# State-space scan and differential attention block with blockwise output projection

A Trainium2 kernel in Tile, and a series of changes to it. Each change is traced through the code, then its result is given.

The kernel normalizes eight 128-row tiles of `x`, transposes them into the high and low parts `uh` and `ul`, and projects the blocks of `w_blocks` on TensorE with three matmuls per contraction step. `ssd_group` runs twice over eight chunks of the state-space scan, and `attend` then runs eight heads in two halves of four steps each; `ssd_group` and `gate` leave transposed results in the DRAM tiles `tt_d`. While `attend` runs, `next_sums` advances twelve generators (eight `sums_t`, four `sums_s`) that store block sums of `w_out` and of `tt_d` in `t_d` and `s3_d`. Seven calls of `product` form the output projection from these sums and further loads of `w_out` and `tt_d`, and `end_row` and `finish` apply the final norm and store the rows. SBUF tiles rotate through a fixed number of slots per tag, dependencies between accesses order the engines, and `dma_next` chains the late loads in issue order.

## The inputs

The reference program's inputs, by name, type and shape:

~~~text
x: float32 [1, 1024, 1024]
norm_gain: float32 [1, 1024]
w_in: float32 [1, 1024, 6672]
conv_w: float32 [1, 4, 1536]
conv_b: float32 [1, 1536]
dt_bias: float32 [1, 16]
a_log: float32 [1, 16]
d_skip: float32 [1, 16]
ssd_norm_gain: float32 [1, 1024]
lambda_q1: float32 [1, 64]
lambda_k1: float32 [1, 64]
lambda_q2: float32 [1, 64]
lambda_k2: float32 [1, 64]
subln_gain: float32 [1, 128]
w_out: float32 [1, 2048, 1024]
final_norm_gain: float32 [1024]
~~~

## The kernel

This version passes the check below.

~~~python
from contextlib import ExitStack
import concourse.bass as bass
import concourse.tile as tile
from concourse import mybir
from concourse._compat import with_exitstack
from concourse.masks import make_identity
F32 = mybir.dt.float32
F32R = mybir.dt.float32r
BF16 = mybir.dt.bfloat16
AF = mybir.ActivationFunctionType
ALU = mybir.AluOpType
AX = mybir.AxisListType
P = 128
S = 1024
D = 1024
NT = S // P
ND = D // P
HALF = 512
EPS = 1e-5
HEADS = 8
DT_COLS = slice(2560, 2576)
B_Z, B_XBC, B_Q, B_K, B_V, B_ZA = 0, 8, 20, 28, 36, 44
N_ROWS = 77
MASKED = -1.0e30
LAMBDA_INIT = 0.8 - 0.6
LN_1024 = 6.931471805599453
SQ_MAX = 3.4028234663852886e38 * 2.0**-24
O_MAX = 1.9e19
@with_exitstack
def kernel_body(
    ctx: ExitStack,
    tc: tile.TileContext,
    x: bass.AP,
    w_blocks: bass.AP,
    w_dt: bass.AP,
    w_out: bass.AP,
    rows: bass.AP,
    vectors: bass.AP,
    out: bass.AP,
):
    nc = tc.nc
    V, A, G, T = nc.vector, nc.scalar, nc.gpsimd, nc.tensor
    dma = nc.sync.dma_start
    const = ctx.enter_context(tc.tile_pool(name="const", bufs=1))
    big = ctx.enter_context(tc.tile_pool(name="big", bufs=1))
    sm = ctx.enter_context(tc.tile_pool(name="sm", bufs=4))
    psum = ctx.enter_context(tc.tile_pool(name="psum", bufs=1, space=bass.MemoryType.PSUM))
    dram = ctx.enter_context(tc.tile_pool(name="dram", bufs=1, space=bass.MemoryType.DRAM))
    def big_tile(tag, bufs, shape, dt=F32, name=None):
        return big.tile(shape, dt, tag=tag, bufs=bufs, name=name or tag)
    def tA(shape, dt=F32, name="tA"):
        return big_tile("A", 4, shape, dt, name)
    def tB(shape, dt=F32, name="tB"):
        return big_tile("B", 3, shape, dt, name)
    def tG(shape, dt=F32, name="tG"):
        return big_tile("G", 13, shape, dt, name)
    def tH(shape, dt=F32, name="tH"):
        return big_tile("H", 5, shape, dt, name)
    def tK(shape, dt=F32, name="tK"):
        return big_tile("K", 4, shape, dt, name)
    def tRaw(name="raw"):
        return big_tile("raw", 2, [P, ND, P], F32, name)
    def ps_mm():
        return psum.tile([P, HALF], F32, tag="mm", bufs=2, name="mm")
    ps_pool = [None]
    def ps_s():
        return ps_pool[0].tile([P, S], F32, tag="S", bufs=2, name="S")
    def ps_1():
        return ps_pool[0].tile([P, HALF], F32, tag="S1", bufs=4, name="S1")
    def ps_t():
        return psum.tile([P, HALF], F32, tag="tp", bufs=1, name="tp")
    def ps_o():
        return psum.tile([P, HALF], F32, tag="o", bufs=1, name="o")
    def bcast(ap, n):
        return bass.AP(ap.tensor, ap.offset, [[0, P], [1, n]])
    xf = x.flatten_outer_dims()
    of = out.flatten_outer_dims()
    w_out2 = w_out.flatten_outer_dims()
    tt_d = {
        (k0, k1): [dram.tile([k1 - k0, P, HALF], F32, name=f"tt_d{k0}_{n}") for n in range(2)]
        for k0, k1 in ((0, 4), (4, 8), (8, 12), (12, 15), (15, 16))
    }
    def tt_of(k, t):
        (k0, _), tiles = next((ks, v) for ks, v in tt_d.items() if ks[0] <= k < ks[1])
        return tiles[t // 4], k - k0
    acs_d = dram.tile([P, P], F32, name="acs_d")
    def load_raw(blocks, name):
        raws = []
        for n, b in enumerate(blocks):
            raw = tRaw(f"raw_{name}{n}")
            dma(raw, w_blocks[b])
            raws.append(raw)
        return raws
    ident = const.tile([P, P], F32, name="ident")
    make_identity(nc, ident)
    x_t = [tG([P, D], name=f"x{t}") for t in range(NT)]
    for t in range(4):
        dma(x_t[t], xf[t * P : (t + 1) * P, :])
    prow = tK([P, P], name="prow")
    V.memset(prow[64:128, :], 0.0)
    dma(prow[0:N_ROWS, :], rows)
    wdt_raw = tK([P, ND, 16], name="wdt_raw")
    dma(wdt_raw, w_dt)
    raw_z0 = load_raw((B_Z, B_Z + 1), "z00")
    raw_bc0 = [tA([P, ND, P], name=f"raw_bc0{n}") for n in range(2)]
    for n, raw in enumerate(raw_bc0):
        dma(raw, w_blocks[B_XBC + 8 + 2 * n])
    for t in range(4, NT):
        dma(x_t[t], xf[t * P : (t + 1) * P, :])
    vecs = const.tile([P, 3, 16], F32, name="vecs")
    dma(vecs, bass.AP(vectors.tensor, vectors.offset, [[0, P], [16, 3], [1, 16]]))
    lams = tK([P, 6, 64], name="lams")
    dma(lams[:, 0:4, :], bass.AP(vectors.tensor, vectors.offset + 48, [[0, P], [64, 4], [1, 64]]))
    half_pow = const.tile([P, 8], F32, name="half_pow")
    V.memset(half_pow, -0.5)
    junk = const.tile([P, P], BF16, name="junk")
    pp = ps_o()
    T.transpose(pp[:, :P], prow, ident)
    cwb = const.tile([P, 60], F32, name="cwb")
    ng = const.tile([P, 8], F32, name="ng")
    A.activation(ng, pp[:, 60:68], AF.Copy)
    A.activation(cwb, pp[:, 0:60], AF.Copy, scale=0.5)
    sg = const.tile([P, 8], F32, name="sg")
    A.activation(sg, pp[:, 68:76], AF.Copy, scale=0.5)
    g8 = const.tile([P, 1], F32, name="g8")
    A.activation(g8, pp[:, 76:77], AF.Copy, scale=0.5 * (1.0 - LAMBDA_INIT))
    ps_pool[0] = tc.tile_pool(name="psum_ssd", bufs=1, space=bass.MemoryType.PSUM)
    phase = ExitStack()
    ps_pool[0] = phase.enter_context(ps_pool[0])
    uh = [big_tile("u", 4, [P, ND, HALF], F32R, f"uh{n}") for n in range(2)]
    ul = [big_tile("u", 4, [P, ND, HALF], F32R, f"ul{n}") for n in range(2)]
    def rsqrt_mean(ss, n, scale, name):
        m = sm.tile([P, n], F32, tag=f"ms{n}", name=f"m_{name}")
        G.tensor_scalar(m, ss, scale, EPS, ALU.mult, ALU.add)
        r = sm.tile([P, n], F32, tag=f"rs{n}", name=f"r_{name}")
        G.tensor_tensor(r, m, half_pow[:, :n], ALU.pow)
        return r
    for half in range(2):
        for t in range(4 * half, 4 * half + 4):
            ss = sm.tile([P, 1], F32, tag="ss1", name=f"ssx{t}")
            A.activation(tH([P, D], BF16, "sqx"), x_t[t], AF.Square, accum_out=ss)
            r = rsqrt_mean(ss, 1, 1.0 / D, f"x{t}")
            V.tensor_scalar(x_t[t], x_t[t], r, None, ALU.mult)
        for d in range(ND):
            pt = ps_t() if d == 4 else ps_o() if d == 5 else ps_1()
            for t in range(4):
                T.transpose(pt[:, t * P : (t + 1) * P], x_t[4 * half + t][:, d * P : (d + 1) * P], ident)
            A.activation(uh[half][:, d, :], pt, AF.Copy, scale=ng[:, d : d + 1])
            V.scalar_tensor_tensor(
                ul[half][:, d, :], pt, ng[:, d : d + 1], uh[half][:, d, :].bitcast(F32), op0=ALU.mult, op1=ALU.subtract
            )
    def load_w(b0, b1, name, raws=None):
        hi = big_tile("whi", 2, [P, ND, 2 * P], F32R, f"hi_{name}")
        lo = big_tile("wlo", 2, [P, ND, 2 * P], F32R, f"lo_{name}")
        for n, raw in enumerate(raws or load_raw((b0, b1), name)):
            cut = slice(n * P, (n + 1) * P)
            A.activation(hi[:, :, cut], raw, AF.Copy)
            V.tensor_tensor(lo[:, :, cut], raw, hi[:, :, cut].bitcast(F32), ALU.subtract)
        return hi, lo
    def proj_ch(w, n, half, ps):
        hi, lo = w
        cut = slice(n * P, (n + 1) * P)
        for d in range(ND):
            T.matmul(ps, hi[:, d, cut], uh[half][:, d, :], start=(d == 0), stop=False)
            T.matmul(ps, hi[:, d, cut], ul[half][:, d, :], start=False, stop=False)
            T.matmul(ps, lo[:, d, cut], uh[half][:, d, :], start=False, stop=(d == ND - 1))
    def proj_tok(w, t, ps):
        hi, lo = w
        half, cut = t // 4, slice((t % 4) * P, (t % 4 + 1) * P)
        for d in range(ND):
            T.matmul(ps, uh[half][:, d, cut], hi[:, d, :], start=(d == 0), stop=False)
            T.matmul(ps, uh[half][:, d, cut], lo[:, d, :], start=False, stop=False)
            T.matmul(ps, ul[half][:, d, cut], hi[:, d, :], start=False, stop=(d == ND - 1))
    tri = const.tile([P, P], F32, name="tri")
    G.memset(tri, 1.0)
    G.affine_select(
        out=tri, in_=tri, compare_op=ALU.is_ge, fill=0.0, base=0, pattern=[[1, P]], channel_multiplier=-1
    )
    nega = const.tile([P, 16], F32, name="nega")
    A.activation(nega, vecs[:, 1, :], AF.Exp)
    V.tensor_scalar(nega, nega, -1.0, None, ALU.mult)
    def const_tile(name):
        return const.tile([P, NT, 16], F32, name=name)
    def heads_bc(ap):
        return ap.unsqueeze(1).to_broadcast([P, NT, 16])
    dts, acs, ea, dec, cd = (const_tile(n) for n in ("dts", "acs", "ea", "dec", "cd"))
    def flat(ap):
        return ap.rearrange("p t h -> p (t h)")
    dtmp = tH([P, 4, NT, 16], name="dtmp")
    dtv, dta, dtb, dtc = (dtmp[:, n] for n in range(4))
    def find_dt():
        V.scalar_tensor_tensor(dta, dtv, -1.0, dtv, op0=ALU.mult, op1=ALU.min)
        A.activation(dta, dta, AF.Exp)
        V.tensor_scalar(dtb, dta, 2.0, None, ALU.add)
        V.reciprocal(dtb, dtb)
        V.tensor_tensor(dta, dta, dtb, ALU.mult)
        V.tensor_tensor(dtb, dta, dta, ALU.mult)
        V.tensor_scalar(dtc, dtb, 1.0 / 17.0, None, ALU.mult)
        for k in range(7, 0, -1):
            V.scalar_tensor_tensor(dtc, dtc, 1.0 / (2 * k + 1), dtb, op0=ALU.add, op1=ALU.mult)
        V.scalar_tensor_tensor(dtc, dtc, 1.0, dta, op0=ALU.add, op1=ALU.mult)
        V.tensor_scalar(dtv, dtv, 0.0, None, ALU.max)
        V.scalar_tensor_tensor(dts, dtc, 2.0, dtv, op0=ALU.mult, op1=ALU.add)
        V.tensor_tensor(dta, dts, heads_bc(nega), ALU.mult)
        ones = tK([P, P], name="ones")
        V.memset(ones, 1.0)
        pac = ps_1()
        T.matmul(pac[:, 0:P], tri, dta.rearrange("p t h -> p (t h)"), start=True, stop=True)
        T.matmul(pac[:, P : 2 * P], ones, dta.rearrange("p t h -> p (t h)"), start=True, stop=True)
        V.tensor_copy(flat(acs), pac[:, 0:P])
        V.tensor_tensor(flat(dec), pac[:, P : 2 * P], flat(acs), ALU.subtract)
        A.activation(flat(dec), flat(dec), AF.Exp)
        V.tensor_tensor(dec, dec, dts, ALU.mult)
        A.activation(flat(ea), flat(acs), AF.Exp)
        A.activation(flat(cd), pac[:, P : 2 * P], AF.Exp)
        pat = ps_1()
        T.transpose(pat[:, :P], flat(acs), ident)
        acsT = tH([P, P], name="acsT")
        V.tensor_copy(acsT, pat[:, :P])
        dma(acs_d, acsT)
    def conv_proj(w, n, j, half, raw, acc):
        ps = ps_mm()
        proj_ch(w, n, half, ps)
        cut = slice(half * HALF, (half + 1) * HALF)
        A.activation(raw[:, cut], ps, AF.Copy)
        A.activation(acc[:, cut], ps, AF.Identity, bias=cwb[:, 48 + j : 49 + j], scale=cwb[:, 36 + j : 37 + j])
    def conv_taps(j, raw, acc):
        for k in range(1, 4):
            c = 12 * (3 - k) + j
            V.scalar_tensor_tensor(
                acc[:, k:S], raw[:, 0 : S - k], cwb[:, c : c + 1], acc[:, k:S], op0=ALU.mult, op1=ALU.add
            )
        res = tG([P, S], name=f"cv{j}")
        A.activation(raw, acc, AF.Tanh)
        V.scalar_tensor_tensor(res, raw, 1.0, acc, op0=ALU.add, op1=ALU.mult)
        return res
    def conv(w, n, j):
        raw, acc = tB([P, S], name=f"cr{j}"), tB([P, S], name=f"ca{j}")
        for half in range(2):
            conv_proj(w, n, j, half, raw, acc)
        return conv_taps(j, raw, acc)
    def conv_first(w):
        two = [(make([P, S], name=f"cr{j}"), make([P, S], name=f"ca{j}")) for j, make in ((8, tB), (10, tA))]
        for half in range(2):
            for n in range(2):
                conv_proj(w, n, 8 + 2 * n, half, *two[n])
        return [conv_taps(8 + 2 * n, *two[n]) for n in range(2)]
    def h8(ap):
        return ap.unsqueeze(2).to_broadcast([P, 8, 64])
    def v8(ap):
        return ap.rearrange("p (h c) -> p h c", h=8)
    def proj_gate(w, q, z):
        ps = ps_mm()
        for b in range(2):
            proj_tok(w, 2 * q + b, ps[:, b * 256 : (b + 1) * 256])
        psv = ps.rearrange("p (b c) -> p b c", b=2)
        A.activation(z, psv, AF.Tanh, scale=0.5)
        V.scalar_tensor_tensor(z, z, 1.0, psv, op0=ALU.add, op1=ALU.mult)
    def proj_gate_half(w, half, name):
        z = tG([P, 4, 256], name=name)
        for a in range(2):
            proj_gate(w, 2 * half + a, z[:, 2 * a : 2 * a + 2, :])
        return z
    D3 = [(0, 3), (3, 6), (6, 8)]
    NZ = 2 * P + 16
    w_z0 = []
    for d0, d1 in D3:
        hi, lo = (tG([P, d1 - d0, NZ], F32R, f"wz_{n}{d0}") for n in ("hi", "lo"))
        for n, raw in enumerate(raw_z0 + [wdt_raw]):
            cut = slice(n * P, min(NZ, (n + 1) * P))
            if n == 1:
                V.tensor_copy(hi[:, :, cut], raw[:, d0:d1, :])
            else:
                A.activation(hi[:, :, cut], raw[:, d0:d1, :], AF.Copy)
            G.tensor_tensor(lo[:, :, cut], raw[:, d0:d1, :], hi[:, :, cut].bitcast(F32), ALU.subtract)
        w_z0 += [(hi[:, d, :], lo[:, d, :]) for d in range(d1 - d0)]
    def proj_first(half):
        z = tG([P, 4, 256], name=f"z00{half}")
        for t in range(4):
            ps = ps_mm()[:, :NZ]
            cut = slice(t * P, (t + 1) * P)
            for d in range(ND):
                hi, lo = w_z0[d]
                T.matmul(ps, uh[half][:, d, cut], hi, start=(d == 0), stop=False)
                T.matmul(ps, uh[half][:, d, cut], lo, start=False, stop=False)
                T.matmul(ps, ul[half][:, d, cut], hi, start=False, stop=(d == ND - 1))
            A.activation(z[:, t, :], ps[:, :256], AF.Tanh, scale=0.5)
            V.scalar_tensor_tensor(z[:, t, :], z[:, t, :], 1.0, ps[:, :256], op0=ALU.add, op1=ALU.mult)
            V.tensor_tensor(dtv[:, 4 * half + t, :], ps[:, 256:NZ], vecs[:, 0, :], ALU.add)
        return z
    def ssd_group(g):
        hs = slice(8 * g, 8 * g + 8)
        w = load_w(B_XBC + 8 + g, B_XBC + 10 + g, f"bc{g}", raw_bc0 if g == 0 else None)
        if g == 0:
            bT, cT = conv_first(w)
        else:
            bT, cT = conv(w, 0, 8 + g), conv(w, 1, 10 + g)
        b_s = tG([P, NT, P], name=f"b_s{g}")
        cbm = tG([P, NT, P], name=f"cbm{g}")
        for q in range(2):
            pt, po = ps_t(), ps_o()
            for t in range(4):
                cut, cc = slice(t * P, (t + 1) * P), slice((4 * q + t) * P, (4 * q + t + 1) * P)
                T.transpose(pt[:, cut], bT[:, cc], ident)
                T.matmul(po[:, cut], bT[:, cc], cT[:, cc], start=True, stop=True)
            A.activation(b_s[:, 4 * q : 4 * q + 4, :], pt.rearrange("p (t c) -> p t c", t=4), AF.Copy)
            V.tensor_tensor(
                cbm[:, 4 * q : 4 * q + 4, :],
                po.rearrange("p (t c) -> p t c", t=4),
                tri.unsqueeze(1).to_broadcast([P, 4, P]),
                ALU.mult,
            )
        xsT = []
        for k in range(2):
            w = load_w(B_XBC + 4 * g + 2 * k, B_XBC + 4 * g + 2 * k + 1, f"xs{g}{k}")
            for n in range(2):
                xsT.append(conv(w, n, 4 * g + 2 * k + n))
        if g == 0:
            z0 = z_first
        else:
            zw = load_w(B_Z + 4 * g, B_Z + 4 * g + 1, f"z{g}0")
            z0 = [proj_gate_half(zw, half, f"z{g}0{half}") for half in range(2)]
        zw = load_w(B_Z + 4 * g + 2, B_Z + 4 * g + 3, f"z{g}1")
        z1 = {}
        def gate_tok(t, y):
            if t in (0, 2):
                pair = tK([P, 2, 256], name=f"z{g}1{t}")
                proj_gate(zw, t // 2, pair)
                z1.update({t + k: pair[:, k, :] for k in range(2)})
            for k, z in enumerate((z0[t // 4][:, t % 4, :], z1[t])):
                cut = slice(k * 256, (k + 1) * 256)
                V.tensor_tensor(y[:, cut], y[:, cut], z, ALU.mult)
            ss = sm.tile([P, 1], F32, tag="ss1", name=f"ssy{g}{t}")
            tT = tH([P, 4, P], name=f"tT{g}{t}")
            A.activation(tT.rearrange("p k c -> p (k c)"), y, AF.Square, accum_out=ss)
            r = rsqrt_mean(ss, 1, 1.0 / (4 * HALF), f"y{g}{t}")
            A.activation(y, y, AF.Copy, scale=r)
            po = ps_o()
            for k in range(4):
                T.transpose(po[:, k * P : (k + 1) * P], y[:, k * P : (k + 1) * P], ident)
            for k in range(4):
                A.activation(
                    tT[:, k, :], po[:, k * P : (k + 1) * P], AF.Copy, scale=sg[:, 4 * g + k : 4 * g + k + 1]
                )
            td = tt_of(4 * g, t)[0]
            dma(td[:, :, (t % 4) * P : (t % 4 + 1) * P].rearrange("k p s -> p k s"), tT)
        st = None
        for t in range(NT):
            tc_ = slice(t * P, (t + 1) * P)
            m = tA([P, 8, P], name=f"m{g}{t}")
            row = (t * 16 + 8 * g) * P
            dma(m, bass.AP(acs_d.tensor, acs_d.offset + row, [[0, P], [P, 8], [1, P]]))
            for h in range(8):
                A.activation(
                    m[:, h, :], m[:, h, :], AF.Relu, bias=acs[:, t, 8 * g + h : 8 * g + h + 1], scale=-1.0
                )
            A.activation(m, m, AF.Exp, scale=-1.0)
            V.tensor_tensor(m, m, cbm[:, t, :].unsqueeze(1).to_broadcast([P, 8, P]), ALU.mult)
            pt = ps_t()
            for k in range(4):
                T.transpose(pt[:, k * P : (k + 1) * P], xsT[k][:, tc_], ident)
            xx = tA([P, 2, HALF], name=f"xx{g}{t}")
            V.tensor_tensor(v8(xx[:, 0, :]), v8(pt), h8(dts[:, t, hs]), ALU.mult)
            y = tH([P, HALF], name=f"y{g}{t}")
            V.tensor_tensor(v8(y), v8(pt), h8(vecs[:, 2, hs]), ALU.mult)
            pyd = ps_1()
            for h in range(8):
                T.matmul(
                    pyd[:, h * 64 : (h + 1) * 64],
                    m[:, h, :],
                    xx[:, 0, h * 64 : (h + 1) * 64],
                    start=True,
                    stop=True,
                )
            if t > 0:
                pyo = ps_1()
                T.matmul(pyo, cT[:, tc_], st, start=True, stop=True)
            if t < NT - 1:
                V.tensor_tensor(v8(xx[:, 1, :]), v8(pt), h8(dec[:, t, hs]), ALU.mult)
                pst = ps_1()
                T.matmul(pst, b_s[:, t, :], xx[:, 1, :], start=True, stop=True)
                st_new = tK([P, HALF], name=f"st{g}{t}")
                if t == 0:
                    A.activation(st_new, pst, AF.Copy)
                else:
                    G.tensor_tensor(v8(st_new), v8(st), h8(cd[:, t, hs]), ALU.mult)
                    V.tensor_tensor(st_new, st_new, pst, ALU.add)
            V.tensor_tensor(y, y, pyd, ALU.add)
            if t > 0:
                tmp = tH([P, HALF], name=f"yo{g}{t}")
                V.tensor_tensor(v8(tmp), v8(pyo), h8(ea[:, t, hs]), ALU.mult)
                G.tensor_tensor(y, y, tmp, ALU.add)
            if t < NT - 1:
                st = st_new
            if t == 3:
                z1_late = proj_gate_half(zw, 1, f"z{g}11")
                z1.update({4 + k: z1_late[:, k, :] for k in range(4)})
            if t > 0:
                gate_tok(t - 1, y_last)
            y_last = y
        gate_tok(NT - 1, y_last)
    z_first = [proj_first(half) for half in range(2)]
    find_dt()
    for g in range(2):
        ssd_group(g)
    phase.close()
    ps_pool[0] = ctx.enter_context(tc.tile_pool(name="psum_att", bufs=1, space=bass.MemoryType.PSUM))
    dist = tG([P, S], name="dist")
    G.iota(dist, pattern=[[1, S]], base=-(S - P), channel_multiplier=-1, allow_small_or_imprecise_dtypes=True)
    G.affine_select(
        out=dist, in_=dist, compare_op=ALU.is_ge, fill=MASKED, base=S - P, pattern=[[-1, S]], channel_multiplier=1
    )
    V.tensor_tensor(lams[:, 4:6, :], lams[:, 0:2, :], lams[:, 2:4, :], ALU.mult)
    ls = const.tile([P, 2], F32, name="ls")
    V.tensor_reduce(ls, lams[:, 4:6, :], AX.X, ALU.add)
    A.activation(ls, ls, AF.Exp)
    neglam = const.tile([P, 1], F32, name="neglam")
    V.tensor_tensor(neglam, ls[:, 1:2], ls[:, 0:1], ALU.subtract)
    V.tensor_scalar(neglam, neglam, -LAMBDA_INIT, None, ALU.add)
    def proj_qk(h):
        w = load_w(B_Q + h, B_K + h, f"qk{h}")
        scale = 0.125 * 2.0 ** (h + 1)
        qs, ks = [], []
        for half in range(2):
            pq = ps_mm()
            proj_ch(w, 0, half, pq)
            qm = [tG([P, 2, HALF], F32R, name=f"q{h}{half}{m}") for m in range(2)]
            for m in range(2):
                rows, other = slice(64 * m, 64 * m + 64), slice(64 - 64 * m, 128 - 64 * m)
                A.activation(qm[m][rows, 0, :], pq[rows, :], AF.Copy, scale=scale)
                V.scalar_tensor_tensor(
                    qm[m][rows, 1, :], pq[rows, :], scale, qm[m][rows, 0, :].bitcast(F32), op0=ALU.mult, op1=ALU.subtract
                )
                dma(qm[m][other, :, :].bitcast(F32), qm[m][rows, :, :].bitcast(F32))
            pk = ps_mm()
            proj_ch(w, 1, half, pk)
            kk = tG([P, 2, HALF], F32R, name=f"k{h}{half}")
            for m in range(2):
                rows, other = slice(64 * m, 64 * m + 64), slice(64 - 64 * m, 128 - 64 * m)
                A.activation(kk[rows, m, :], pk[rows, :], AF.Copy)
                V.tensor_tensor(kk[other, m, :], pk[rows, :], kk[rows, m, :].bitcast(F32), ALU.subtract)
            qs.append(qm)
            ks.append(kk)
        return qs, ks
    def proj_v(p):
        w = load_w(B_V + 2 * p, B_V + 2 * p + 1, f"v{p}")
        vs = []
        for half in range(2):
            v = tG([P, 4, 256], name=f"v{p}{half}")
            for a in range(2):
                ps = ps_mm()
                for b in range(2):
                    proj_tok(w, 4 * half + 2 * a + b, ps[:, b * 256 : (b + 1) * 256])
                A.activation(v[:, 2 * a : 2 * a + 2, :], ps.rearrange("p (b c) -> p b c", b=2), AF.Copy)
            vs.append(v)
        return vs
    def attend(h, half, qkc, vs):
        qs, ks = qkc
        slope = 2.0 ** -(h + 1)
        vcut = slice((h % 2) * P, (h % 2 + 1) * P)
        po = ps_o()
        sums = sm.tile([P, 2, 4], F32, tag="sums", name=f"sums{h}{half}")
        for ii in range(4):
            i = 4 * half + ii
            n = (i + 1) * P
            qcut = slice(ii * P, (ii + 1) * P)
            small = sm.tile([P, 6], F32, tag="small", name=f"small{h}{i}")
            mx, nb, c = small[:, 0:2], small[:, 2:4], small[:, 4:6]
            sb = []
            pss = [ps_s(), ps_s()]
            for kh in range(half + 1):
                width = HALF if kh < half else max(256, n - kh * HALF)
                os = [ps[:, kh * HALF : kh * HALF + width] for ps in pss]
                for m in range(2):
                    for part in range(2):
                        T.matmul(
                            os[m], qs[half][m][:, part, qcut], ks[kh][:, m, :width], start=(part == 0), stop=(part == 1)
                        )
            for m in range(2):
                ps = pss[m]
                s = tA([P, S], name=f"s{h}{i}{m}")
                V.tensor_tensor_reduce(
                    out=s[:, :n],
                    in0=ps[:, :n],
                    in1=dist[:, S - n : S],
                    op0=ALU.add,
                    op1=ALU.max,
                    scale=1.0,
                    scalar=-3.0e38,
                    accum_out=mx[:, m : m + 1],
                )
                V.tensor_scalar(
                    nb[:, m : m + 1],
                    mx[:, m : m + 1],
                    -slope,
                    -LN_1024 if m == 0 else 0.0,
                    ALU.mult,
                    ALU.add,
                )
                A.activation(
                    s[:, :n],
                    s[:, :n],
                    AF.Exp,
                    bias=nb[:, m : m + 1],
                    scale=slope,
                    accum_out=sums[:, m, ii : ii + 1],
                )
                sb.append(s)
            V.reciprocal(c[:, 0:1], sums[:, 1, ii : ii + 1])
            V.scalar_tensor_tensor(
                c[:, 1:2], sums[:, 0, ii : ii + 1], c[:, 0:1], neglam, op0=ALU.mult, op1=ALU.mult
            )
            V.scalar_tensor_tensor(
                sb[0][:, :n], sb[1][:, :n], c[:, 1:2], sb[0][:, :n], op0=ALU.mult, op1=ALU.add
            )
            wT = tB([P, NT, P], name=f"wT{h}{i}")
            for b0 in range(0, i + 1, 4):
                nb_ = min(4, i + 1 - b0)
                pt = ps_t()
                for b in range(nb_):
                    T.transpose(
                        pt[:, b * P : (b + 1) * P], sb[0][:, (b0 + b) * P : (b0 + b + 1) * P], ident
                    )
                A.activation(
                    wT[:, b0 : b0 + nb_, :], pt[:, : nb_ * P].rearrange("p (b c) -> p b c", c=P), AF.Copy
                )
            for kb in range(i + 1):
                T.matmul(
                    po[:, qcut], wT[:, kb, :], vs[kb // 4][:, kb % 4, vcut], start=(kb == 0), stop=(kb == i)
                )
            yield None
        oc = tH([P, HALF], name=f"oc{h}{half}")
        V.tensor_scalar(oc, po, O_MAX, -O_MAX, ALU.min, ALU.max)
        ss = sm.tile([P, 4], F32, tag="ss4", name=f"sso{h}{half}")
        for ii in range(4):
            A.activation(
                junk[:, :P],
                oc[:, ii * P : (ii + 1) * P],
                AF.Square,
                scale=2.0**-12,
                accum_out=ss[:, ii : ii + 1],
            )
        inv = sm.tile([P, 4], F32, tag="inv", name=f"inv{h}{half}")
        V.reciprocal(inv, sums[:, 0, :])
        V.scalar_tensor_tensor(ss, ss, 2.0 * SQ_MAX, inv, op0=ALU.min, op1=ALU.mult)
        V.tensor_tensor(ss, ss, inv, ALU.mult)
        keep = sm.tile([P, 4], F32, tag="keep", name=f"keep{h}{half}")
        V.scalar_tensor_tensor(keep, ss, SQ_MAX, inv, op0=ALU.is_lt, op1=ALU.mult)
        V.tensor_scalar(ss, ss, SQ_MAX, None, ALU.min)
        r = rsqrt_mean(ss, 4, 2.0**24 / P, f"o{h}{half}")
        V.tensor_tensor(r, r, keep, ALU.mult)
        yield oc, r
    def gate(h, half, normed, z):
        vcut = slice((h % 2) * P, (h % 2 + 1) * P)
        oc, r = normed
        tt = tH([P, HALF], name=f"t{h}{half}")
        for ii in range(4):
            cut = slice(ii * P, (ii + 1) * P)
            V.scalar_tensor_tensor(
                tt[:, cut], oc[:, cut], r[:, ii : ii + 1], z[:, ii, vcut], op0=ALU.mult, op1=ALU.mult
            )
        pt = ps_t()
        for ii in range(4):
            cut = slice(ii * P, (ii + 1) * P)
            T.transpose(pt[:, cut], tt[:, cut], ident)
        tT = tH([P, HALF], name=f"tTa{h}{half}")
        A.activation(tT, pt, AF.Copy, scale=g8)
        td, k = tt_of(8 + h, 4 * half)
        A.dma_start(td[k], tT)
        if h == HEADS - 1 and half == 1:
            with tc.issue_after(s2_found):
                for q in range(2):
                    cut = slice(q * 256, (q + 1) * 256)
                    V.scalar_tensor_tensor(
                        s2[q, 4][:, 3, :], pt[:, cut], g8, s3_last[0][:, cut], op0=ALU.mult, op1=ALU.subtract
                    )
    NB = 8
    t_d = {n: dram.tile([NB, P, HALF], F32, name=f"t_d{n}") for n in (1, 2, 3, 4)}
    s3_d = dram.tile([NB, P, HALF], F32, name="s3_d")
    def w_quarter(kh, nh):
        src = w_out2[kh * D : (kh + 1) * D, nh * HALF : (nh + 1) * HALF]
        return src.rearrange("(a p) c -> a p c", p=P)
    def pin(ins):
        return tc.keep_in_program_order(ins)
    def sums_t(k):
        b11, b12, b21, b22 = (tK([P, HALF], name=f"b{i}{j}{k}") for i in range(1, 3) for j in range(1, 3))
        for raw, i, j in ((b22, 1, 1), (b12, 0, 1), (b11, 0, 0), (b21, 1, 0)):
            pin(dma(raw, w_quarter(i, j)[k]))
        yield
        pin(V.tensor_tensor(b12, b22, b12, ALU.subtract))
        dma(t_d[3][k], b12)
        V.tensor_tensor(b11, b12, b11, ALU.add)
        dma(t_d[2][k], b11)
        V.tensor_tensor(b21, b21, b11, ALU.subtract)
        dma(t_d[4][k], b21)
        V.tensor_tensor(b22, b22, b11, ALU.subtract)
        dma(t_d[1][k], b22)
        yield
    def sums_s(k):
        a11, a21 = ([tK([P, HALF], name=f"a{i}1{k + n}") for n in range(2)] for i in range(1, 3))
        for half, raws in enumerate((a11, a21)):
            for n, raw in enumerate(raws):
                td, j = tt_of(k + n, 4 * half)
                pin(dma(raw, td[j]))
        yield
        pin(V.tensor_tensor(a11[0], a11[0], a21[0], ALU.subtract))
        dma(s3_d[k], a11[0])
        V.tensor_tensor(a11[1], a11[1], a21[1], ALU.subtract)
        dma(s3_d[k + 1], a11[1])
        yield
    sums = [sums_t(k) for k in range(NB)] + [sums_s(k) for k in range(0, NB, 2)]
    begun = []
    def next_sums():
        if begun:
            next(begun.pop())
        if sums:
            begun.append(sums.pop(0))
            next(begun[0])
    def raw_tile(shape, dt=F32, name=None):
        return big_tile("raw", 2, shape, dt, name)
    queued = []
    def dma_next(dst, src):
        if queued and queued[0] is not None:
            with tc.issue_after(queued[0]):
                queued[0] = dma(dst, src).ins
        else:
            ins = dma(dst, src).ins
            if queued:
                queued[0] = ins
    def b_tiles(name):
        return [big_tile("u", 4, [P, NB, HALF], F32R, f"{name}_{n}") for n in ("hi", "lo")]
    def prep_b(name, src, makers):
        hi, lo = b_tiles(name)
        k = 0
        for make, n in makers:
            raw = make([P, n, HALF], name=f"r{name}{k}")
            dma_next(raw, src[k : k + n].rearrange("a p c -> p a c"))
            cut = slice(k, k + n)
            A.activation(hi[:, cut, :], raw, AF.Copy)
            V.tensor_tensor(lo[:, cut, :], raw, hi[:, cut, :].bitcast(F32), ALU.subtract)
            k += n
        return hi, lo
    def load_a(raw, th, kh, q, k0, n):
        k = k0
        while k < k0 + n:
            (b0, b1), tiles = next((ks, v) for ks, v in tt_d.items() if ks[0] <= 8 * kh + k < ks[1])
            e = min(k0 + n, b1 - 8 * kh)
            src = tiles[th][8 * kh + k - b0 : 8 * kh + e - b0, :, q * 256 : (q + 1) * 256]
            dma_next(raw[:, k - k0 : e - k0, :], src.rearrange("k p s -> p k s"))
            k = e
    def prep_a(name, q, cuts, piece):
        hi = big_tile("whi", 2, [P, NB, 256], F32R, f"{name}h{q}")
        lo = big_tile("wlo", 2, [P, NB, 256], F32R, f"{name}l{q}")
        for k0, k1 in zip(cuts, cuts[1:]):
            raw = piece(q, k0, k1 - k0)
            cut = slice(k0, k1)
            A.activation(hi[:, cut, :], raw, AF.Copy)
            V.tensor_tensor(lo[:, cut, :], raw, hi[:, cut, :].bitcast(F32), ALU.subtract)
        return hi, lo
    BY2, BY4, BY4_LAST = (0, 2, 4, 6, 8), (0, 4, 8), (0, 4, 7, 8)
    def piece_of(th, kh, make):
        def piece(q, k0, n):
            raw = make([P, n, 256], name=f"ra{th}{kh}{q}{k0}")
            load_a(raw, th, kh, q, k0, n)
            return raw
        return piece
    def load_s3(raw, q, k0, n):
        dma_next(raw, s3_d[k0 : k0 + n, :, q * 256 : (q + 1) * 256].rearrange("k p s -> p k s"))
    def piece_s3(q, k0, n):
        raw = tK([P, n, 256], name=f"s3{q}{k0}")
        load_s3(raw, q, k0, n)
        return raw
    s2, s3_last = {}, []
    def find_s2():
        s3_last.append(tH([P, HALF], name="s3_last"))
        dma(s3_last[0], s3_d[NB - 1])
        for q in range(2):
            for k0, n in ((0, 4), (4, 3)):
                raw = s2[q, k0] = tA([P, 4, 256], name=f"s2{q}{k0}")
                load_a(raw[:, :n, :], 1, 1, q, k0, n)
                sub = (raw_tile if (q, k0) == (1, 4) else tB)([P, n, 256], name=f"s3b{q}{k0}")
                load_s3(sub, q, k0, n)
                found = V.tensor_tensor(raw[:, :n, :], raw[:, :n, :], sub, ALU.subtract)
        return found.ins
    def piece_s2(q, k0, n):
        return s2[q, k0 // 4 * 4][:, k0 % 4 : k0 % 4 + n, :]
    def piece_s1(q, k0, n):
        raw = piece_of(0, 0, tB)(q, k0, n)
        V.tensor_tensor(raw, raw, s2[q, k0], ALU.add)
        return raw
    def piece_s4(q, k0, n):
        raw = piece_of(0, 1, tB)(q, k0, n)
        V.tensor_tensor(raw, raw, s2[q, k0], ALU.subtract)
        return raw
    def product(a, b, pieces=((0, HALF),)):
        (bh, bl) = b
        for i in range(4):
            th, tl = a[i // 2]
            cut = slice((i % 2) * P, (i % 2 + 1) * P)
            for c0, c1 in pieces if i == 3 else ((0, HALF),):
                ps = ps_mm()
                for k in range(NB):
                    T.matmul(ps[:, c0:c1], th[:, k, cut], bh[:, k, c0:c1], start=(k == 0), stop=False)
                    T.matmul(ps[:, c0:c1], th[:, k, cut], bl[:, k, c0:c1], start=False, stop=False)
                    T.matmul(ps[:, c0:c1], tl[:, k, cut], bh[:, k, c0:c1], start=False, stop=(k == NB - 1))
                yield i, c0, c1, ps[:, c0:c1]
    waiting = []
    def run(h, half, qkc, vs, at):
        unit = attend(h, half, qkc, vs)
        for n in range(4):
            next(unit)
            if n in at and waiting:
                gate(*waiting.pop(0))
        return next(unit)
    for p in range(HEADS // 2):
        h = 2 * p
        qkc = proj_qk(h)
        vs = proj_v(p)
        even = []
        for half in range(2):
            even.append(run(h, half, qkc, vs, (1,)))
            next_sums()
        zw = load_w(B_ZA + 2 * p, B_ZA + 2 * p + 1, f"za{p}")
        last = p == HEADS // 2 - 1
        zs = [proj_gate_half(zw, half, f"za{p}{half}") for half in range(1 if last else 2)]
        qkc = proj_qk(h + 1)
        if last:
            zs.append(proj_gate_half(zw, 1, f"za{p}1"))
        waiting += [(h, half, even[half], zs[half]) for half in range(2)]
        if last:
            with tc.high_priority(-2000):
                b1 = prep_b("b11", w_quarter(0, 0), [(raw_tile, 2)] * 4)
                a1 = [prep_a("a11", q, BY2, piece_of(0, 0, tK)) for q in range(2)]
                b7 = prep_b("t3", t_d[3], [(raw_tile, 2)] * 4)
        for half in range(2):
            at = (2,) if last and half else (2, 3)
            waiting.append((h + 1, half, run(h + 1, half, qkc, vs, at), zs[half]))
            next_sums()
    while len(waiting) > 1:
        gate(*waiting.pop(0))
    p1 = [tG([P, 2, HALF], name=f"p1{q}") for q in range(2)]
    for i, _, _, ps in product(a1, b1):
        A.activation(p1[i // 2][:, i % 2, :], ps, AF.Copy)
    a7 = [prep_a("s3", q, BY2, piece_s3) for q in range(2)]
    p7 = [tG([P, 2, HALF], name=f"p7{q}") for q in range(2)]
    for i, _, _, ps in product(a7, b7):
        A.activation(p7[i // 2][:, i % 2, :], ps, AF.Copy)
    b2 = prep_b("b21", w_quarter(1, 0), [(raw_tile, 2)] * 4)
    a2 = [prep_a("a12", q, BY2, piece_of(0, 1, tK)) for q in range(2)]
    b_raws = [(raw_tile, 2), (tK, 1), (tK, 1)] * 2
    xts = []
    for t in range(NT):
        xts.append(tG([P, 2, HALF], name=f"xr{t}"))
        dma(xts[t].rearrange("p n c -> p (n c)"), xf[t * P : (t + 1) * P, :])
    queued.append(None)
    s2_found = find_s2()
    gate(*waiting.pop(0))
    ssf = sm.tile([P, NT, 4], F32, tag="ssf", bufs=1, name="ssf")
    ss = [ssf[:, t, :] for t in range(NT)]
    seen = [0] * NT
    def add(t, n, what, c0=0, c1=HALF):
        xt = xts[t][:, n, c0:c1]
        V.tensor_tensor(xt, xt, what, ALU.add)
    def end_row(t, n, c0=0, c1=HALF):
        xt, k = xts[t][:, n, c0:c1], seen[t]
        seen[t] += 1
        A.activation(tH([P, c1 - c0], BF16, "sqf"), xt, AF.Square, accum_out=ss[t][:, k : k + 1])
        if k == 0:
            V.tensor_scalar(ss[t][:, 0:1], ss[t][:, 0:1], 1.0 / D, EPS, ALU.mult, ALU.add)
        else:
            V.scalar_tensor_tensor(
                ss[t][:, 0:1], ss[t][:, k : k + 1], 1.0 / D, ss[t][:, 0:1], op0=ALU.mult, op1=ALU.add
            )
        if t == NT - 1:
            V.tensor_tensor(xt, xt, fg[:, n * HALF + c0 : n * HALF + c1], ALU.mult)
    def finish(t):
        r = sm.tile([P, 1], F32, tag="rs1", name=f"r_f{t}")
        G.tensor_tensor(r, ss[t][:, 0:1], half_pow[:, :1], ALU.pow)
        for n in range(2):
            xt = xts[t][:, n, :]
            if t < NT - 1:
                V.scalar_tensor_tensor(xt, xt, r, fg[:, n * HALF : (n + 1) * HALF], op0=ALU.mult, op1=ALU.mult)
            elif n == 0:
                V.tensor_scalar(xt, xt, r, None, ALU.mult)
            else:
                A.activation(xt, xt, AF.Copy, scale=r)
            dma(of[t * P : (t + 1) * P, n * HALF : (n + 1) * HALF], xt)
    for i, _, _, ps in product(a2, b2):
        add(i, 0, ps)
        add(i, 0, p1[i // 2][:, i % 2, :])
        end_row(i, 0)
    b6 = prep_b("t2", t_d[2], b_raws)
    a6 = [prep_a("s2", q, BY4_LAST, piece_s2) for q in range(2)]
    for i, _, _, ps in product(a6, b6):
        u = p1[i // 2][:, i % 2, :]
        V.tensor_tensor(u, u, ps, ALU.add)
        add(i, 1, u)
        V.tensor_tensor(u, u, p7[i // 2][:, i % 2, :], ALU.add)
        add(4 + i, 1, u)
        add(4 + i, 0, u)
    fg = tG([P, D], name="fg")
    dma_next(fg, bass.AP(vectors.tensor, vectors.offset + 304, [[0, P], [1, D]]))
    b5 = prep_b("t1", t_d[1], b_raws)
    a5 = [prep_a("s1", q, BY4, piece_s1) for q in range(2)]
    for i, _, _, ps in product(a5, b5):
        add(i, 1, ps)
        add(4 + i, 1, ps)
        end_row(4 + i, 1)
    b3 = prep_b("b22", w_quarter(1, 1), b_raws)
    a3 = [prep_a("s4", q, BY4, piece_s4) for q in range(2)]
    for i, _, _, ps in product(a3, b3):
        add(i, 1, ps)
        end_row(i, 1)
        finish(i)
    b4 = prep_b("t4", t_d[4], b_raws)
    a4 = [prep_a("a22", q, BY4, piece_of(1, 1, tB)) for q in range(2)]
    for i, c0, c1, ps in product(a4, b4, ((0, 256), (256, HALF))):
        add(4 + i, 0, ps, c0, c1)
        end_row(4 + i, 0, c0, c1)
        if c1 == HALF:
            finish(4 + i)
_OUTS = [((1, 1024, 1024), 'float32')]
def kernel(**inputs):
    import numpy as _np
    import concourse.bacc as _bacc
    import concourse.tile as _tile
    from concourse import mybir as _mybir
    from concourse.bass_utils import run_bass_kernel_spmd as _run
    inputs = {name: _np.asarray(a) for name, a in inputs.items()}
    w_in = inputs["w_in"][0]
    cols = _np.concatenate([w_in[:, : DT_COLS.start], w_in[:, DT_COLS.stop :]], axis=1)
    packed = {
        "x": inputs["x"],
        "w_blocks": cols.reshape(ND, P, -1, P).transpose(2, 1, 0, 3),
        "w_dt": w_in[:, DT_COLS].reshape(ND, P, 16).transpose(1, 0, 2),
        "w_out": inputs["w_out"],
        "rows": _np.concatenate(
            [inputs[n].reshape(-1, P) for n in ("conv_w", "conv_b", "norm_gain", "ssd_norm_gain", "subln_gain")]
        ),
        "vectors": _np.concatenate(
            [
                inputs[n].reshape(-1)
                for n in ("dt_bias", "a_log", "d_skip", "lambda_q1", "lambda_q2", "lambda_k1", "lambda_k2",
                          "final_norm_gain")
            ]
        ),
    }
    nc = _bacc.Bacc("TRN2", target_bir_lowering=False, num_devices=1)
    arrays, args = {}, []
    for name, a in packed.items():
        a = _np.ascontiguousarray(a)
        arrays[f"in_{name}_dram"] = a
        args.append(nc.dram_tensor(f"in_{name}_dram", a.shape, _mybir.dt.from_np(a.dtype), kind="ExternalInput").ap())
    for i, (shape, dtype) in enumerate(_OUTS):
        dt = _mybir.dt.from_np(_np.dtype(dtype))
        args.append(nc.dram_tensor(f"out_{i}_dram", shape, dt, kind="ExternalOutput").ap())
    with _tile.TileContext(nc, schedule_with_timeline_sim=True) as tc:
        kernel_body(tc, *args)
    r = _run(nc, [arrays], core_ids=[0])
    got = tuple(r.results[0][f"out_{i}_dram"] for i in range(len(_OUTS)))
    return got[0]
~~~

## The check

Each version is built for the chip and then run in the instruction-level simulator with its race detector on. The run must end, and the outputs must be finite and agree with the reference within bounds. A version can fail by a data race (a PSUM bank conflict among them), a semaphore race, a deadlock, NaN or inf, wrong values, a read of memory that it has not written, or a refusal by the build. The simulator fills memory that was never written with NaN and refuses most reads of bytes that still belong to an earlier tile. Tile gives a tile its slot at its first write; tiles of one tag take their slots in the order in which the code first writes them, while other ready work may be reordered; a deadlock over slots is found when the kernel is built.

## Change 1, to the kernel above

~~~diff
--- before.py
+++ after.py
@@ -575,7 +575,7 @@
                         s2[q, 4][:, 3, :], pt[:, cut], g8, s3_last[0][:, cut], op0=ALU.mult, op1=ALU.subtract
                     )
     NB = 8
-    t_d = {n: dram.tile([NB, P, HALF], F32, name=f"t_d{n}") for n in (1, 2, 3, 4)}
+    t_d = {n: dram.tile([NB, P, HALF] if n == 3 else [NB, 2, P, HALF], F32, name=f"t_d{n}") for n in (1, 2, 3, 4)}
     s3_d = dram.tile([NB, P, HALF], F32, name="s3_d")
     def w_quarter(kh, nh):
         src = w_out2[kh * D : (kh + 1) * D, nh * HALF : (nh + 1) * HALF]
@@ -583,18 +583,27 @@
     def pin(ins):
         return tc.keep_in_program_order(ins)
     def sums_t(k):
-        b11, b12, b21, b22 = (tK([P, HALF], name=f"b{i}{j}{k}") for i in range(1, 3) for j in range(1, 3))
+        b11, b12, b21, b22 = (tK([P, 2, HALF], name=f"b{i}{j}{k}") for i in range(1, 3) for j in range(1, 3))
         for raw, i, j in ((b22, 1, 1), (b12, 0, 1), (b11, 0, 0), (b21, 1, 0)):
-            pin(dma(raw, w_quarter(i, j)[k]))
+            pin(dma(raw[:, 0, :], w_quarter(i, j)[k]))
         yield
-        pin(V.tensor_tensor(b12, b22, b12, ALU.subtract))
-        dma(t_d[3][k], b12)
-        V.tensor_tensor(b11, b12, b11, ALU.add)
-        dma(t_d[2][k], b11)
-        V.tensor_tensor(b21, b21, b11, ALU.subtract)
-        dma(t_d[4][k], b21)
-        V.tensor_tensor(b22, b22, b11, ALU.subtract)
-        dma(t_d[1][k], b22)
+        def split(n, b):
+            hi = b[:, 1, :].bitcast(F32R)
+            A.activation(hi, b[:, 0, :], AF.Copy)
+            V.tensor_tensor(b[:, 0, :].bitcast(F32R), b[:, 0, :], b[:, 1, :], ALU.subtract)
+            dma(t_d[n][k].rearrange("n p c -> p n c"), b)
+        t1, t2, t3, t4 = (b[:, 0, :] for b in (b22, b11, b12, b21))
+        pin(V.tensor_tensor(t3, t1, t3, ALU.subtract))
+        dma(t_d[3][k], t3)
+        V.tensor_tensor(t2, t3, t2, ALU.add)
+        yield
+        pin(V.tensor_tensor(t4, t4, t2, ALU.subtract))
+        V.tensor_tensor(t1, t1, t2, ALU.subtract)
+        yield
+        split(2, b11)
+        yield
+        split(4, b21)
+        split(1, b22)
         yield
     def sums_s(k):
         a11, a21 = ([tK([P, HALF], name=f"a{i}1{k + n}") for n in range(2)] for i in range(1, 3))
@@ -609,13 +618,13 @@
         dma(s3_d[k + 1], a11[1])
         yield
     sums = [sums_t(k) for k in range(NB)] + [sums_s(k) for k in range(0, NB, 2)]
-    begun = []
     def next_sums():
-        if begun:
-            next(begun.pop())
         if sums:
-            begun.append(sums.pop(0))
-            next(begun[0])
+            try:
+                next(sums[0])
+            except StopIteration:
+                sums.pop(0)
+                next_sums()
     def raw_tile(shape, dt=F32, name=None):
         return big_tile("raw", 2, shape, dt, name)
     queued = []
@@ -639,6 +648,12 @@
             A.activation(hi[:, cut, :], raw, AF.Copy)
             V.tensor_tensor(lo[:, cut, :], raw, hi[:, cut, :].bitcast(F32), ALU.subtract)
             k += n
+        return hi, lo
+    def load_b(name, parts):
+        hi, lo = b_tiles(name)
+        for k in range(0, NB, 2):
+            for n, part in ((1, hi), (0, lo)):
+                dma_next(part[:, k : k + 2, :].bitcast(F32), parts[k : k + 2, n].rearrange("a p c -> p a c"))
         return hi, lo
     def load_a(raw, th, kh, q, k0, n):
         k = k0
@@ -709,6 +724,7 @@
         unit = attend(h, half, qkc, vs)
         for n in range(4):
             next(unit)
+            next_sums()
             if n in at and waiting:
                 gate(*waiting.pop(0))
         return next(unit)
@@ -719,7 +735,6 @@
         even = []
         for half in range(2):
             even.append(run(h, half, qkc, vs, (1,)))
-            next_sums()
         zw = load_w(B_ZA + 2 * p, B_ZA + 2 * p + 1, f"za{p}")
         last = p == HEADS // 2 - 1
         zs = [proj_gate_half(zw, half, f"za{p}{half}") for half in range(1 if last else 2)]
@@ -735,7 +750,6 @@
         for half in range(2):
             at = (2,) if last and half else (2, 3)
             waiting.append((h + 1, half, run(h + 1, half, qkc, vs, at), zs[half]))
-            next_sums()
     while len(waiting) > 1:
         gate(*waiting.pop(0))
     p1 = [tG([P, 2, HALF], name=f"p1{q}") for q in range(2)]
@@ -789,7 +803,7 @@
         add(i, 0, ps)
         add(i, 0, p1[i // 2][:, i % 2, :])
         end_row(i, 0)
-    b6 = prep_b("t2", t_d[2], b_raws)
+    b6 = load_b("t2", t_d[2])
     a6 = [prep_a("s2", q, BY4_LAST, piece_s2) for q in range(2)]
     for i, _, _, ps in product(a6, b6):
         u = p1[i // 2][:, i % 2, :]
@@ -800,7 +814,7 @@
         add(4 + i, 0, u)
     fg = tG([P, D], name="fg")
     dma_next(fg, bass.AP(vectors.tensor, vectors.offset + 304, [[0, P], [1, D]]))
-    b5 = prep_b("t1", t_d[1], b_raws)
+    b5 = load_b("t1", t_d[1])
     a5 = [prep_a("s1", q, BY4, piece_s1) for q in range(2)]
     for i, _, _, ps in product(a5, b5):
         add(i, 1, ps)
@@ -812,7 +826,7 @@
         add(i, 1, ps)
         end_row(i, 1)
         finish(i)
-    b4 = prep_b("t4", t_d[4], b_raws)
+    b4 = load_b("t4", t_d[4])
     a4 = [prep_a("a22", q, BY4, piece_of(1, 1, tB)) for q in range(2)]
     for i, c0, c1, ps in product(a4, b4, ((0, 256), (256, HALF))):
         add(4 + i, 0, ps, c0, c1)
~~~

The change has sums_t store t1, t2 and t4 already split into high and low parts through wider b tiles, reads them back with load_b, and calls next_sums after every step of attend. Two things are to be checked: whether every generator in sums runs to its end before t_d and s3_d are read, and whether the four "K" slots, at their new size, fit SBUF beside the other pools.

`sums_t` now has five `yield` lines and `sums_s` has two, so the twelve generators need 8 × 5 + 4 × 2 = 48 calls; an ended generator costs none, because `except StopIteration` pops it and calls `next_sums()` again. `run` is entered sixteen times and makes four calls each time, 64 in all, and 56 of them stand before `a1` and `b7`. Every sum is stored before its reader.

A "K" slot has the size of the largest tile of its tag. `tK([P, 2, HALF], ...)` takes 2 × 512 × 4 = 4096 bytes per partition, where every other "K" tile takes at most 2048, so four slots take 16 KiB. The other tags are A 16, B 12, G 52, H 10, raw 8, u 64, whi 16 and wlo 16, together 194 KiB.

The pool "big" therefore asks for 210 KiB per partition. The Trainium skill's SBUF page leaves 208 of 224 KiB after the DMA-descriptor scratch, and "const" and "sm" need some of that too. The pool cannot be placed, and the build refuses it.

Verdict: the build refuses it.

Result: the version was refused by the build.

~~~text
ValueError: Not enough space for pool "big" with 210 kb per partition, max_allocated=0 in MemoryType.SB. There was 203.40625 kb per partition left
  Pool allocated at kernel.py:45
  line 872, in kernel: kernel_body(tc, *args)
~~~

## Change 2, to the kernel above

~~~diff
--- before.py
+++ after.py
@@ -575,7 +575,7 @@
                         s2[q, 4][:, 3, :], pt[:, cut], g8, s3_last[0][:, cut], op0=ALU.mult, op1=ALU.subtract
                     )
     NB = 8
-    t_d = {n: dram.tile([NB, P, HALF], F32, name=f"t_d{n}") for n in (1, 2, 3, 4)}
+    t_d = {n: dram.tile([NB, P, HALF] if n == 3 else [NB, 2, P, HALF], F32, name=f"t_d{n}") for n in (1, 2, 3, 4)}
     s3_d = dram.tile([NB, P, HALF], F32, name="s3_d")
     def w_quarter(kh, nh):
         src = w_out2[kh * D : (kh + 1) * D, nh * HALF : (nh + 1) * HALF]
@@ -587,14 +587,24 @@
         for raw, i, j in ((b22, 1, 1), (b12, 0, 1), (b11, 0, 0), (b21, 1, 0)):
             pin(dma(raw, w_quarter(i, j)[k]))
         yield
-        pin(V.tensor_tensor(b12, b22, b12, ALU.subtract))
-        dma(t_d[3][k], b12)
-        V.tensor_tensor(b11, b12, b11, ALU.add)
-        dma(t_d[2][k], b11)
-        V.tensor_tensor(b21, b21, b11, ALU.subtract)
-        dma(t_d[4][k], b21)
-        V.tensor_tensor(b22, b22, b11, ALU.subtract)
-        dma(t_d[1][k], b22)
+        def split(n, b):
+            hi = tH([P, HALF], F32R, f"t{n}h{k}")
+            A.activation(hi, b, AF.Copy)
+            dma(t_d[n][k, 1], hi.bitcast(F32))
+            V.tensor_tensor(b.bitcast(F32R), b, hi.bitcast(F32), ALU.subtract)
+            dma(t_d[n][k, 0], b)
+        t1, t2, t3, t4 = b22, b11, b12, b21
+        pin(V.tensor_tensor(t3, t1, t3, ALU.subtract))
+        dma(t_d[3][k], t3)
+        V.tensor_tensor(t2, t3, t2, ALU.add)
+        yield
+        pin(V.tensor_tensor(t4, t4, t2, ALU.subtract))
+        V.tensor_tensor(t1, t1, t2, ALU.subtract)
+        yield
+        split(2, t2)
+        yield
+        split(4, t4)
+        split(1, t1)
         yield
     def sums_s(k):
         a11, a21 = ([tK([P, HALF], name=f"a{i}1{k + n}") for n in range(2)] for i in range(1, 3))
@@ -609,13 +619,13 @@
         dma(s3_d[k + 1], a11[1])
         yield
     sums = [sums_t(k) for k in range(NB)] + [sums_s(k) for k in range(0, NB, 2)]
-    begun = []
     def next_sums():
-        if begun:
-            next(begun.pop())
         if sums:
-            begun.append(sums.pop(0))
-            next(begun[0])
+            try:
+                next(sums[0])
+            except StopIteration:
+                sums.pop(0)
+                next_sums()
     def raw_tile(shape, dt=F32, name=None):
         return big_tile("raw", 2, shape, dt, name)
     queued = []
@@ -639,6 +649,12 @@
             A.activation(hi[:, cut, :], raw, AF.Copy)
             V.tensor_tensor(lo[:, cut, :], raw, hi[:, cut, :].bitcast(F32), ALU.subtract)
             k += n
+        return hi, lo
+    def load_b(name, parts):
+        hi, lo = b_tiles(name)
+        for k in range(0, NB, 2):
+            for n, part in ((1, hi), (0, lo)):
+                dma_next(part[:, k : k + 2, :].bitcast(F32), parts[k : k + 2, n].rearrange("a p c -> p a c"))
         return hi, lo
     def load_a(raw, th, kh, q, k0, n):
         k = k0
@@ -709,6 +725,7 @@
         unit = attend(h, half, qkc, vs)
         for n in range(4):
             next(unit)
+            next_sums()
             if n in at and waiting:
                 gate(*waiting.pop(0))
         return next(unit)
@@ -719,7 +736,6 @@
         even = []
         for half in range(2):
             even.append(run(h, half, qkc, vs, (1,)))
-            next_sums()
         zw = load_w(B_ZA + 2 * p, B_ZA + 2 * p + 1, f"za{p}")
         last = p == HEADS // 2 - 1
         zs = [proj_gate_half(zw, half, f"za{p}{half}") for half in range(1 if last else 2)]
@@ -735,7 +751,6 @@
         for half in range(2):
             at = (2,) if last and half else (2, 3)
             waiting.append((h + 1, half, run(h + 1, half, qkc, vs, at), zs[half]))
-            next_sums()
     while len(waiting) > 1:
         gate(*waiting.pop(0))
     p1 = [tG([P, 2, HALF], name=f"p1{q}") for q in range(2)]
@@ -789,7 +804,7 @@
         add(i, 0, ps)
         add(i, 0, p1[i // 2][:, i % 2, :])
         end_row(i, 0)
-    b6 = prep_b("t2", t_d[2], b_raws)
+    b6 = load_b("t2", t_d[2])
     a6 = [prep_a("s2", q, BY4_LAST, piece_s2) for q in range(2)]
     for i, _, _, ps in product(a6, b6):
         u = p1[i // 2][:, i % 2, :]
@@ -800,8 +815,9 @@
         add(4 + i, 0, u)
     fg = tG([P, D], name="fg")
     dma_next(fg, bass.AP(vectors.tensor, vectors.offset + 304, [[0, P], [1, D]]))
-    b5 = prep_b("t1", t_d[1], b_raws)
-    a5 = [prep_a("s1", q, BY4, piece_s1) for q in range(2)]
+    a5 = [prep_a("s1", 0, BY4, piece_s1)]
+    b5 = load_b("t1", t_d[1])
+    a5.append(prep_a("s1", 1, BY4, piece_s1))
     for i, _, _, ps in product(a5, b5):
         add(i, 1, ps)
         add(4 + i, 1, ps)
@@ -812,8 +828,9 @@
         add(i, 1, ps)
         end_row(i, 1)
         finish(i)
-    b4 = prep_b("t4", t_d[4], b_raws)
-    a4 = [prep_a("a22", q, BY4, piece_of(1, 1, tB)) for q in range(2)]
+    a4 = [prep_a("a22", 0, BY4, piece_of(1, 1, tB))]
+    b4 = load_b("t4", t_d[4])
+    a4.append(prep_a("a22", 1, BY4, piece_of(1, 1, tB)))
     for i, c0, c1, ps in product(a4, b4, ((0, 256), (256, HALF))):
         add(4 + i, 0, ps, c0, c1)
         end_row(4 + i, 0, c0, c1)
~~~

The change stores t1, t2 and t4 split into high and low parts, the high part passing through a tH tile, loads them with load_b, and calls next_sums after every step of attend. Two things are to be checked: whether the hi tiles of split can rotate through the five "H" slots among oc, tt and tT without deadlock, and whether every generator in sums finishes before t_d and s3_d are read.

At most two `oc` tiles wait at once: both halves of an even head, until `gate` takes them at n = 2 and n = 3 of the next odd run. `gate` adds one `tt` and one `tTa`, which makes four of five "H" slots. A `hi` tile is written by `A.activation(hi, b, AF.Copy)` and read by `dma(t_d[n][k, 1], hi.bitcast(F32))` and by the subtraction into `b`, a "K" tile that already has its slot. Neither reader needs a later "H" tile, so each `hi` drains and passes its slot on. No circle forms. The `load_b` transfers wait for "u" slots that `product(a7, b7)`, `product(a2, b2)` and `product(a5, b5)` free; `a7`, `b7`, `a2` and `b2` are loaded outside the `dma_next` chain, and the loads of `a5` and `b5` stand ahead of those of t4 in it.

`sums_t` has five yields and `sums_s` two, so 8 × 5 + 4 × 2 = 48 calls finish all twelve generators. `run` makes 16 × 4 = 64 calls, and 56 precede `a1` and `b7` in the code. Every store into `t_d` and `s3_d` thus stands before its load, which is ordered behind it. `split(2, t2)` follows the two subtractions that read `t2`, and `load_b` fetches index 1 into `hi` and 0 into `lo`, as `split` stored them.

Verdict: it passes the check.

Result: the version passed the check.

## Change 3, on top of change 2

~~~diff
--- before.py
+++ after.py
@@ -815,9 +815,8 @@
         add(4 + i, 0, u)
     fg = tG([P, D], name="fg")
     dma_next(fg, bass.AP(vectors.tensor, vectors.offset + 304, [[0, P], [1, D]]))
-    a5 = [prep_a("s1", 0, BY4, piece_s1)]
     b5 = load_b("t1", t_d[1])
-    a5.append(prep_a("s1", 1, BY4, piece_s1))
+    a5 = [prep_a("s1", q, BY4, piece_s1) for q in range(2)]
     for i, _, _, ps in product(a5, b5):
         add(i, 1, ps)
         add(4 + i, 1, ps)
@@ -828,9 +827,8 @@
         add(i, 1, ps)
         end_row(i, 1)
         finish(i)
-    a4 = [prep_a("a22", 0, BY4, piece_of(1, 1, tB))]
     b4 = load_b("t4", t_d[4])
-    a4.append(prep_a("a22", 1, BY4, piece_of(1, 1, tB)))
+    a4 = [prep_a("a22", q, BY4, piece_of(1, 1, tB)) for q in range(2)]
     for i, c0, c1, ps in product(a4, b4, ((0, 256), (256, HALF))):
         add(4 + i, 0, ps, c0, c1)
         end_row(4 + i, 0, c0, c1)
~~~

The change issues load_b for t1 and t4 before both prep_a calls of a5 and a4, rather than between them. Two things are to be checked: whether the dma_next chain can wait there for the "u" slots without holding back a transfer that frees them, and whether the "B", "whi" and "wlo" tiles of a5 and a4 still find their slots in the new order.

`queued.append(None)` stands after the loads of `b2`, `a2` and `xts`, so none of these is in the chain. "u" has four slots and each right operand takes two: t1 takes the pair of `b2`, and t4 takes the pair of `b5`. The pair of `b2` is freed by `product(a2, b2)`, whose operands and `xts` rows were loaded outside the chain. The pair of `b5` is freed by `product(a5, b5)`; the loads of `b5`, `fg` and both halves of `a5` stand ahead of t4 in the chain. No waiting transfer has its release behind it.

`a5` makes four pieces through three "B" slots. The fourth waits until the first is split into `a5[0]`, which takes the "whi" and "wlo" slots that `a6[0]` frees after i = 1 of `product(a6, b6)`. The loads for `a6` and `b6` precede those of t1. `a4` likewise waits on `a3[0]`, freed by `product(a3, b3)`, and the loads of `a3` and `b3` precede those of t4. Every slot comes free from earlier work.

Verdict: it passes the check.

Result: the version passed the check.

## Change 4, on top of change 2

~~~diff
--- before.py
+++ after.py
@@ -619,13 +619,13 @@
         dma(s3_d[k + 1], a11[1])
         yield
     sums = [sums_t(k) for k in range(NB)] + [sums_s(k) for k in range(0, NB, 2)]
+    begun = []
     def next_sums():
+        if begun:
+            next(begun.pop())
         if sums:
-            try:
-                next(sums[0])
-            except StopIteration:
-                sums.pop(0)
-                next_sums()
+            begun.append(sums.pop(0))
+            next(begun[0])
     def raw_tile(shape, dt=F32, name=None):
         return big_tile("raw", 2, shape, dt, name)
     queued = []
~~~

The change puts back the next_sums that resumes the generator held in begun and then starts the next one from sums. Two things are to be checked: whether each sums_t generator is resumed often enough to pass all of its yields and write every part of t_d, and whether the "K" tiles of one generator are released before the next generator first writes its own.

`next(begun.pop())` removes a generator from `begun` as it resumes it, and nothing puts it back. Each generator therefore receives two `next` calls: one when it is started and one at the following call of `next_sums`. The 64 calls cannot add to that. Two suffice for `sums_s`, which has two yields. In `sums_t` the first stops after the loads; the second computes `t3`, stores it with `dma(t_d[3][k], t3)`, computes `t2` and stops at the second of five yields. `split(2, t2)`, `split(4, t4)` and `split(1, t1)` are never reached.

The "K" tiles hold up. After the second `next`, b22, b12 and b11 have their loads, two vector operations and one store as accessors, and b21 has only its load. All of these are issued before the next generator's loads, so the four slots are released to it.

`t_d[3]` and `s3_d` are complete, so `b7` and `a7` read stored values. `b6 = load_b("t2", t_d[2])` then fetches rows 0 and 1 at index 1, which no line wrote, and gets NaN. `t_d[1]` and `t_d[4]` are equally empty but stand later in the `dma_next` chain.

Verdict: it produces NaN or inf.

Result: the version produced NaN or inf.

~~~text
NonfiniteError: t_d2_3097 has 131072 nan elements, 100%
~~~

## Change 5, to the kernel above

~~~diff
--- before.py
+++ after.py
@@ -697,8 +697,8 @@
         for i in range(4):
             th, tl = a[i // 2]
             cut = slice((i % 2) * P, (i % 2 + 1) * P)
+            ps = ps_mm()
             for c0, c1 in pieces if i == 3 else ((0, HALF),):
-                ps = ps_mm()
                 for k in range(NB):
                     T.matmul(ps[:, c0:c1], th[:, k, cut], bh[:, k, c0:c1], start=(k == 0), stop=False)
                     T.matmul(ps[:, c0:c1], th[:, k, cut], bl[:, k, c0:c1], start=False, stop=False)
@@ -716,10 +716,7 @@
         h = 2 * p
         qkc = proj_qk(h)
         vs = proj_v(p)
-        even = []
-        for half in range(2):
-            even.append(run(h, half, qkc, vs, (1,)))
-            next_sums()
+        even = [run(h, half, qkc, vs, (1,)) for half in range(2)]
         zw = load_w(B_ZA + 2 * p, B_ZA + 2 * p + 1, f"za{p}")
         last = p == HEADS // 2 - 1
         zs = [proj_gate_half(zw, half, f"za{p}{half}") for half in range(1 if last else 2)]
~~~

The change takes one ps_mm tile per row block in product, shared by its pieces, and drops the next_sums call after each even-head run. Two things are to be checked: whether the first piece's sums survive in the bank when the second piece begins with start=True, and whether the remaining next_sums calls finish every generator in sums before t_d and s3_d are read.

`ps_mm` gives `[P, HALF]` in F32, 2 KiB, one bank. For i == 3 of the last product, the first piece ends its group in columns 0 to 255 before the second begins with `start=(k == 0)` in columns 256 to 511. The Trainium skill's PSUM page states that such a start clears the bank's written-bits and not its data, and no later matmul of that row block addresses the first columns. The first sums survive, and `add` reads them before the second piece in code order.

Only the odd runs still call `next_sums`, so six calls precede `b7`. They start `sums_t(0)` to `sums_t(5)` and finish 0 to 4, which leaves rows 5, 6 and 7 of `t_d[3]` unstored. The third piece of `b7` loads rows 4 and 5, and half of it is NaN.

Calls seven and eight come after `b7` in the code, so the store of row 5 is ordered behind that load. `s3_d` is never written either, but the "K" tiles of `a7` come after those of `a1`, `sums_t(6)` and `sums_t(7)`, and all of these wait for slots that `sums_t(5)` holds until call seven; `b7` waits for no "K" tile.

Verdict: it produces NaN or inf.

Result: the version produced NaN or inf.

~~~text
NonfiniteError: t_d3_3098 has 65536 nan elements, 50%
~~~
